# Early loading of the first attention bias tiles, with small reorderings in the modulation, expert tail, spare-block and final stages

A Trainium2 kernel in raw Bass, reviewed for correctness before it was run.

## The reference

~~~python
import jax, jax.numpy as jnp
from jax import lax
import numpy as np
D_MODEL = 1024
BATCH = 1
SEQ = 1024
DEPTH = 1
GRID_W = 64
CTX_LEN = 256
D_MIX = 1024
D_FOURIER = 256
N_FOURIER_GROUPS = 4
FOURIER_GROUP = D_FOURIER // N_FOURIER_GROUPS
HEAD_DIM = 64
N_NA_HEADS = 12
D_NA = N_NA_HEADS * HEAD_DIM
NA_ROWS_MAX = 8
NA_COLS = 16
ROPE_THETA = 10000.0
N_GROUPS = 4
EXPERTS_PER_GROUP = 8
N_EXPERTS = N_GROUPS * EXPERTS_PER_GROUP
TOP_K = 2
D_EXPERT = 512
MOE_BLOCK = 128
N_MOD = 6
D_IN_PROJ = D_FOURIER + 3 * D_NA
EPS = 1e-6
kernel_name = "hymba_fnet_natten_hmoe_dit"
def rmsnorm(x, g):
    xf = x.astype(jnp.float32)
    r = lax.rsqrt(jnp.mean(xf * xf, axis=-1, keepdims=True) + EPS)
    return (xf * r * g.astype(jnp.float32)).astype(x.dtype)
def adaln(cond, w, b):
    mod = jax.nn.silu(cond) @ w + b
    return [m[:, None, :] for m in jnp.split(mod, N_MOD, axis=-1)]
def modulate(h, shift, scale):
    return h * (1.0 + scale) + shift
def fourier_mix(f, w_fmix):
    b, n, _ = f.shape
    fg = f.astype(jnp.float32).reshape(b, n, N_FOURIER_GROUPS, FOURIER_GROUP)
    fr = jnp.fft.fft2(fg, axes=(1, 3), norm="ortho").real
    return fr.reshape(b, n, D_FOURIER).astype(f.dtype) @ w_fmix
def _rotate(x, pos):
    half = x.shape[-1] // 2
    inv = ROPE_THETA ** (-jnp.arange(half, dtype=jnp.float32) / half)
    ang = pos.astype(jnp.float32)[:, None] * inv[None, :]
    cos = jnp.cos(ang)[None, :, None, :]
    sin = jnp.sin(ang)[None, :, None, :]
    x1, x2 = x[..., :half], x[..., half:]
    return jnp.concatenate([x1 * cos - x2 * sin, x1 * sin + x2 * cos], axis=-1)
def axial_rope(x):
    n = x.shape[1]
    t = jnp.arange(n)
    row, col = t // GRID_W, t % GRID_W
    xf = x.astype(jnp.float32)
    r = HEAD_DIM // 2
    out = jnp.concatenate([_rotate(xf[..., :r], row), _rotate(xf[..., r:], col)], axis=-1)
    return out.astype(x.dtype)
def neighbourhood_attention(q, k, v, k_ctx, v_ctx, rpb):
    b, n, h, hd = q.shape
    rows = n // GRID_W
    ks_r = min(NA_ROWS_MAX, rows)
    scale = HEAD_DIM ** -0.5
    qr = axial_rope(q).reshape(b, rows, GRID_W, h, hd)
    kg = axial_rope(k).reshape(b, rows, GRID_W, h, hd)
    vg = v.reshape(b, rows, GRID_W, h, hd)
    qp = q.reshape(b, rows, GRID_W, h, hd)
    r = jnp.arange(rows)
    row_start = jnp.clip(r - ks_r // 2, 0, rows - ks_r)
    row_idx = row_start[:, None] + jnp.arange(ks_r)[None, :]
    k_blk = kg[:, row_idx]
    v_blk = vg[:, row_idx]
    s_loc = jnp.einsum('brqhd,brkwhd->bhrqkw', qr, k_blk,
                       preferred_element_type=jnp.float32) * scale
    cidx = jnp.arange(GRID_W)
    col_start = jnp.clip(cidx - NA_COLS // 2, 0, GRID_W - NA_COLS)
    col_valid = (cidx[None, :] >= col_start[:, None]) & (cidx[None, :] < col_start[:, None] + NA_COLS)
    dr = row_idx - r[:, None] + (NA_ROWS_MAX - 1)
    dc = jnp.clip(cidx[None, :] - cidx[:, None] + (NA_COLS - 1), 0, 2 * NA_COLS - 2)
    bias = rpb[:, dr[:, None, :, None], dc[None, :, None, :]]
    s_loc = s_loc + bias[None].astype(jnp.float32)
    s_loc = jnp.where(col_valid[None, None, None, :, None, :], s_loc, jnp.finfo(jnp.float32).min)
    s_loc = s_loc.reshape(b, h, rows, GRID_W, ks_r * GRID_W)
    s_ctx = jnp.einsum('brqhd,blhd->bhrql', qp, k_ctx,
                       preferred_element_type=jnp.float32) * scale
    p = jax.nn.softmax(jnp.concatenate([s_loc, s_ctx], axis=-1), axis=-1)
    n_loc = ks_r * GRID_W
    p_loc = p[..., :n_loc].reshape(b, h, rows, GRID_W, ks_r, GRID_W).astype(v.dtype)
    p_ctx = p[..., n_loc:].astype(v.dtype)
    out = (jnp.einsum('bhrqkw,brkwhd->brqhd', p_loc, v_blk)
           + jnp.einsum('bhrql,blhd->brqhd', p_ctx, v_ctx))
    return out.reshape(b, n, h * hd)
def context_attention(q, k, v):
    b, l, h, hd = q.shape
    s = jnp.einsum('blhd,bmhd->bhlm', q, k, preferred_element_type=jnp.float32) * (HEAD_DIM ** -0.5)
    p = jax.nn.softmax(s, axis=-1).astype(v.dtype)
    return jnp.einsum('bhlm,bmhd->blhd', p, v).reshape(b, l, h * hd)
def hierarchical_moe(h2, w_rg, w_re, w_gate, w_up, w_down):
    n, d = h2.shape
    lg = (h2 @ w_rg).astype(jnp.float32)
    pg = jax.nn.softmax(lg, axis=-1)
    g_sel = jnp.argmax(lg, axis=-1)
    le = (h2 @ w_re).astype(jnp.float32).reshape(n, N_GROUPS, EXPERTS_PER_GROUP)
    le_sel = jnp.take_along_axis(le, g_sel[:, None, None], axis=1)[:, 0]
    pe = jax.nn.softmax(le_sel, axis=-1)
    top_w, top_i = lax.top_k(pe, TOP_K)
    top_w = top_w / jnp.sum(top_w, axis=-1, keepdims=True)
    gate = top_w * jnp.take_along_axis(pg, g_sel[:, None], axis=1)
    eid = g_sel[:, None] * EXPERTS_PER_GROUP + top_i
    m = n * TOP_K
    e_flat = eid.reshape(-1)
    tok_flat = jnp.repeat(jnp.arange(n, dtype=jnp.int32), TOP_K)
    gate_flat = gate.reshape(-1)
    order = jnp.argsort(e_flat)
    e_s, tok_s, gate_s = e_flat[order], tok_flat[order], gate_flat[order]
    counts = jnp.bincount(e_flat, length=N_EXPERTS)
    starts = jnp.cumsum(counts) - counts
    pcounts = ((counts + MOE_BLOCK - 1) // MOE_BLOCK) * MOE_BLOCK
    pends = jnp.cumsum(pcounts)
    pstarts = pends - pcounts
    dest = pstarts[e_s] + (jnp.arange(m) - starts[e_s])
    n_blocks = -(-m // MOE_BLOCK) + N_EXPERTS
    p_slots = n_blocks * MOE_BLOCK
    slot_tok = jnp.zeros((p_slots,), jnp.int32).at[dest].set(tok_s)
    slot_gate = jnp.zeros((p_slots,), jnp.float32).at[dest].set(gate_s)
    block_expert = jnp.minimum(
        jnp.searchsorted(pends, jnp.arange(n_blocks) * MOE_BLOCK, side='right'), N_EXPERTS - 1)
    xs = h2[slot_tok].reshape(n_blocks, MOE_BLOCK, d)
    def expert_block(args):
        xb, e = args
        return (jax.nn.silu(xb @ w_gate[e]) * (xb @ w_up[e])) @ w_down[e]
    ys = lax.map(expert_block, (xs, block_expert)).reshape(p_slots, d)
    ys = ys * slot_gate[:, None].astype(ys.dtype)
    return jnp.zeros((n, d), h2.dtype).at[slot_tok].add(ys)
def setup_inputs(seed: int = 0) -> dict:
    key = jax.random.key(seed)
    ks = jax.random.split(key, 20)
    f32 = jnp.float32
    nrm = lambda k, shape, s: jax.random.normal(k, shape, f32) * s
    return {
        "x": nrm(ks[0], (BATCH, SEQ, D_MODEL), 1.0),
        "c": nrm(ks[1], (BATCH, D_MODEL), 1.0),
        "ctx": nrm(ks[2], (BATCH, CTX_LEN, D_MODEL), 1.0),
        "c_ctx": nrm(ks[3], (D_MODEL,), 1.0),
        "w_ada": nrm(ks[4], (DEPTH, D_MODEL, N_MOD * D_MODEL), 0.5 * D_MODEL ** -0.5),
        "b_ada": nrm(ks[5], (DEPTH, N_MOD * D_MODEL), 0.02),
        "g_norm1": 1.0 + nrm(ks[6], (DEPTH, D_MODEL), 0.05),
        "w_in": nrm(ks[7], (DEPTH, D_MODEL, D_IN_PROJ), D_MODEL ** -0.5),
        "w_fmix": nrm(ks[8], (DEPTH, D_FOURIER, D_FOURIER), D_FOURIER ** -0.5),
        "rpb": nrm(ks[9], (DEPTH, N_NA_HEADS, 2 * NA_ROWS_MAX - 1, 2 * NA_COLS - 1), 0.2),
        "g_out": 1.0 + nrm(ks[10], (DEPTH, D_MIX), 0.05),
        "w_out": nrm(ks[11], (DEPTH, D_MIX, D_MODEL), D_MIX ** -0.5),
        "g_norm2": 1.0 + nrm(ks[12], (DEPTH, D_MODEL), 0.05),
        "w_router_group": nrm(ks[13], (DEPTH, D_MODEL, N_GROUPS), D_MODEL ** -0.5),
        "w_router_expert": nrm(ks[14], (DEPTH, D_MODEL, N_EXPERTS), D_MODEL ** -0.5),
        "w_gate": nrm(ks[15], (DEPTH, N_EXPERTS, D_MODEL, D_EXPERT), D_MODEL ** -0.5),
        "w_up": nrm(ks[16], (DEPTH, N_EXPERTS, D_MODEL, D_EXPERT), D_MODEL ** -0.5),
        "w_down": nrm(ks[17], (DEPTH, N_EXPERTS, D_EXPERT, D_MODEL), D_EXPERT ** -0.5),
        "g_final": 1.0 + nrm(ks[18], (D_MODEL,), 0.05),
    }
def reference(x, c, ctx, c_ctx, w_ada, b_ada, g_norm1, w_in, w_fmix, rpb, g_out, w_out, g_norm2,
              w_router_group, w_router_expert, w_gate, w_up, w_down, g_final):
    b, n, d = x.shape
    l = ctx.shape[1]
    xc = ctx
    q_end = D_FOURIER + D_NA
    k_end = D_FOURIER + 2 * D_NA
    for i in range(DEPTH):
        last = i == DEPTH - 1
        sh1, sc1, gt1, sh2, sc2, gt2 = adaln(c, w_ada[i], b_ada[i])
        csh1, csc1, cgt1, csh2, csc2, cgt2 = adaln(c_ctx[None, :], w_ada[i], b_ada[i])
        h = modulate(rmsnorm(x, g_norm1[i]), sh1, sc1)
        hc = modulate(rmsnorm(xc, g_norm1[i]), csh1, csc1)
        p = h @ w_in[i]
        pc = hc @ w_in[i]
        q = p[..., D_FOURIER:q_end].reshape(b, n, N_NA_HEADS, HEAD_DIM)
        k = p[..., q_end:k_end].reshape(b, n, N_NA_HEADS, HEAD_DIM)
        v = p[..., k_end:].reshape(b, n, N_NA_HEADS, HEAD_DIM)
        kc = pc[..., q_end:k_end].reshape(b, l, N_NA_HEADS, HEAD_DIM)
        vc = pc[..., k_end:].reshape(b, l, N_NA_HEADS, HEAD_DIM)
        f_out = fourier_mix(p[..., :D_FOURIER], w_fmix[i])
        na_out = neighbourhood_attention(q, k, v, kc, vc, rpb[i])
        y = jnp.concatenate([rmsnorm(f_out, g_out[i][:D_FOURIER]),
                             rmsnorm(na_out, g_out[i][D_FOURIER:])], axis=-1) @ w_out[i]
        x = x + gt1 * y
        if not last:
            qc = pc[..., D_FOURIER:q_end].reshape(b, l, N_NA_HEADS, HEAD_DIM)
            fc_out = fourier_mix(pc[..., :D_FOURIER], w_fmix[i])
            nac_out = context_attention(qc, kc, vc)
            yc = jnp.concatenate([rmsnorm(fc_out, g_out[i][:D_FOURIER]),
                                  rmsnorm(nac_out, g_out[i][D_FOURIER:])], axis=-1) @ w_out[i]
            xc = xc + cgt1 * yc
        h2 = modulate(rmsnorm(x, g_norm2[i]), sh2, sc2)
        moe = hierarchical_moe(h2.reshape(b * n, d), w_router_group[i], w_router_expert[i],
                               w_gate[i], w_up[i], w_down[i]).reshape(b, n, d)
        x = x + gt2 * moe
        if not last:
            h2c = modulate(rmsnorm(xc, g_norm2[i]), csh2, csc2)
            moec = hierarchical_moe(h2c.reshape(b * l, d), w_router_group[i], w_router_expert[i],
                                    w_gate[i], w_up[i], w_down[i]).reshape(b, l, d)
            xc = xc + cgt2 * moec
    return rmsnorm(x, g_final)
_drawn_inputs = setup_inputs
def setup_inputs(seed=0):
    import zlib
    import numpy as np
    out = dict(_drawn_inputs(seed))
    spreads = {}
    factors = {'g_norm1': 3.441, 'rpb': 3.594, 'g_out': 3.268, 'g_norm2': 2.883}
    for name, (base, spread) in spreads.items():
        noise = np.random.default_rng([zlib.crc32(name.encode()), seed]).standard_normal(out[name].shape)
        drawn = base * np.exp(spread * noise) if base else spread * noise
        out[name] = __import__('jax').numpy.asarray(drawn.astype(out[name].dtype))
    for name, factor in factors.items():
        out[name] = (out[name] * factor).astype(out[name].dtype)
    return out
~~~

## The kernel before

This version passed the check below.

Parts that the change does not touch are left out, as marked.

~~~python
from contextlib import ExitStack
import numpy as np
import concourse.bass as bass
from concourse import mybir
F32 = mybir.dt.float32
F32R = mybir.dt.float32r
BF16 = mybir.dt.bfloat16
I32 = mybir.dt.int32
ALU = mybir.AluOpType
ACT = mybir.ActivationFunctionType
AX = mybir.AxisListType
P = 128
D = 1024
KD = D // P
N = 1024
NT = N // P
L = 256
GW = 64
HD = 64
NH = 12
HP = NH // 2
DF = 256
DN = NH * HD
NG = 4
NE = 32
EPG = NE // NG
DE = 512
KE = DE // P
EPS = 1e-6
QR, QC, KR, KC = 8, 16, 12, 32
LOC = KR * KC
KEYS = LOC + L
COL0 = [0, 8, 24, 32]
NEG = -1.0e30
LOWEST = -3.0e38
START = 1
CAP = P
OVB = 16
RC = 224
CHUNKS, CHUNK = 6, 2048
RING = 4
SPLITS = 5
WHALVES = 3
LISTED = 27
AWAKE = 32
NORMS = [(0, 2), (2, 2), (4, 3), (7, 1)]
# ... lines 47 to 65 left out
class Mem:
    def __init__(self, nc, stack):
        self.nc, self.stack = nc, stack
    def sb(self, name, shape, dt=F32):
        return self.stack.enter_context(self.nc.sbuf_tensor(name, shape, dt))
    def ps(self, name, shape, dt=F32):
        return self.stack.enter_context(self.nc.psum_tensor(name, shape, dt))
    def sem(self, name):
        return self.stack.enter_context(self.nc.semaphore(name))
def halves_of(x):
    return x.rearrange("p (c n) -> p c n", c=2)
def first_tiles(nc, m, a, s):
    with ExitStack() as stack:
# ... lines 79 to 92 left out
        with nc.Block(no_gpsimd_drain=True) as block:
            @block.sync
            def _(sp):
# ... lines 96 to 101 left out
                for k in range(KD):
                    if k >= 4:
                        sp.wait_ge(multiplied, k - 3)
                    sp.dma_start(s.raw[k % 4][:], a.w_ada[k * P:(k + 1) * P, 0:2 * D]).then_inc(w_in[k % 4], 16)
                    if k == 5:
                        load_weights(sp, a, s, 0)
# ... lines 108 to 159 left out
            def _(pe):
# ... lines 161 to 173 left out
                for k in range(KD):
                    if k >= 4:
                        pe.wait_ge(moved_a if k % 2 == 0 else moved_v, k // 2 - 1)
                    for i in range(2):
                        last = pe.transpose(p_t[k % 4][:, i * P:(i + 1) * P], s.x1[:, i, k * P:(k + 1) * P], s.ident[:])
# ... lines 179 to 187 left out
def squares(act, s, junk, g):
# ... lines 189 to 192 left out
    pair = slice(2 * g, 2 * g + 2)
    act.activation(s.root0[:, pair], s.ss0[:, pair], ACT.Sqrt, scale=1.0 / D, bias=s.epsb[:, 0:1]).then_inc(s.rooted, 1)
def inverse_roots(dve, c, s, g):
    pair = slice(2 * g, 2 * g + 2)
# ... lines 197 to 200 left out
def scale_row(engine, s, i):
    x = token_tile(s, i)
    if i % 2 == 0:
        engine.wait_ge(s.inverted, i // 2 + 1)
        engine.activation(x, x, ACT.Copy, scale=s.rstd0[:, i:i + 1]).then_inc(s.normed, 1)
    else:
        engine.tensor_scalar(x, x, s.rstd0[:, i:i + 1], None, ALU.mult).then_inc(s.normed, 1)
def newton(dve, c, r, ss, tmp, width, n=None):
    rr, tt, sq = (r[:], tmp[:], ss[:]) if n is None else (r, tmp, ss)
    c.step(dve.tensor_tensor(tt, rr, rr, ALU.mult))
    c.step(dve.tensor_scalar(sq, sq, 1.0 / width, EPS, ALU.mult, ALU.add))
# ... lines 212 to 215 left out
    return x[:, q % WHALVES, :]
def raw_chunk(s, c):
    return s.home[:] if c == 0 else s.raw[(c - 1) % 2][:]
def raw_half(s, q):
    return raw_chunk(s, q // 2)[:, (q % 2) * (CHUNK // 2):(q % 2 + 1) * (CHUNK // 2)]
def wait_weights(engine, s, c):
    if c == 0:
        engine.wait_ge(s.w0_in, 16)
    else:
        engine.wait_ge(s.w_in[(c - 1) % 2], 16 * ((c - 1) // 2 + 1))
def load_weights(sp, a, s, c):
    src = a.w_chunks[c].rearrange("p k n -> p (k n)")
    sp.dma_start(raw_chunk(s, c), src).then_inc(s.w0_in if c == 0 else s.w_in[(c - 1) % 2], 16)
def load_pair(sp, a, s, hp):
    sp.dma_start(s.heads[hp % 2], a.qk_rows[hp]).then_inc(s.qk_in[hp % 2], 16)
def load_values(sp, a, s, hp, j):
    for g in range(4):
        src = a.v_rows[g * 4 * GW:(g + 1) * 4 * GW, hp * P:(hp + 1) * P]
        src = src.rearrange("(r c) n -> r c n", c=GW)[:, COL0[j]:COL0[j] + KC, :]
        sp.dma_start(s.vh[:, 4 * j + g, :], src).then_inc(s.v_in[j], 16)
def project(nc, m, a, s):
    VC, QC0, FC = 3, 3, 3 + HP
    ITEMS = [10] * VC + [5] * HP + [4]
    FIRST = [sum(ITEMS[:c]) for c in range(len(ITEMS) + 1)]
    with ExitStack() as stack:
        t = Mem(nc, stack)
        junk = t.sb("junk2", [P, D], BF16)
        vrow = [t.sb(f"v_row{b}", [P, 2, 256]) for b in range(2)]
        ab = t.sb("ab", [P, 2, 2 * DF])
        const = t.sb("four_c", [P, 1024])
        tmp = t.sb("tmp2", [P, KD])
# ... lines 247 to 251 left out
        kcon = [vrow[b][:, 0, :] for b in range(2)]
        wa = [s.raw[2 + b][:].rearrange("p (k n) -> p k n", k=2) for b in range(2)]
        acc = [s.home[:, b * D:(b + 1) * D] for b in range(2)]
        ft = s.home[:].rearrange("p (c n) -> p c n", c=2)
        gg = s.x1[:, 0:2, :].rearrange("p a (b n) -> p (a b) n", b=2)
        dft = [s.raw[1][:, b * N:(b + 1) * N].rearrange("p (n c m) -> p n c m", n=NT // 2, c=2) for b in range(2)]
        half = N // 2
        plus, minus = (s.raw[0][:, w * N:(w + 1) * N].rearrange("p (c n) -> p c n", c=2) for w in range(2))
        p_a = [t.ps(f"p_a{b}", [P, 512]) for b in range(3)]
        p_f = [t.ps(f"p_f{b}", [P, 512]) for b in range(4)]
# ... lines 262 to 274 left out
        AB, G = 2, 6
# ... lines 276 to 280 left out
        PAIRS = NT // 2 + 1
        V_OUT = [16 * ((VC * PAIRS + 1 - b) // 2) for b in range(2)]
# ... lines 283 to 288 left out
        with nc.Block(no_gpsimd_drain=True) as block:
            @block.sync
            def _(sp):
# ... lines 292 to 327 left out
                for p in range(HP):
                    if p >= 1 and QC0 + p + 2 <= FC:
                        weights(QC0 + p + 2)
                    if p >= 1:
# ... lines 332 to 335 left out
                    sp.dma_start(dft[b], a.dft[b].rearrange("(n p) c m -> p n c m", p=P)).then_inc(dft_in[b], 16)
                store_keys(HP - 1)
                sp.wait_ge(accs, 32)
                for b in range(2):
                    sp.wait_ge(v_out[b], V_OUT[b])
                for j in range(4):
                    load_values(sp, a, s, 0, j)
                sp.wait_ge(plain_out, 16 * HP)
                for w in range(2):
                    sp.wait_ge(turned_out[w], 16 * HP)
                    sp.wait_ge(context_out[w], 16 * (HP // 2))
                load_pair(sp, a, s, 0)
                for i in range(2, NT):
                    sp.wait_ge(four, G + i - 1)
                    sp.dma_start(dft[i % 2], a.dft[i].rearrange("(n p) c m -> p n c m", p=P)).then_inc(dft_in[i % 2], 16)
            @block.gpsimd
            def _(pool):
                pool.memset(middle, 0.0).then_inc(folded, 1)
                pool.wait_ge(folded, 1)
                for c in range(2):
                    wait_moved(pool, FIRST[FC] + 2 * c + 1)
                    fwd, back = ft[:, c, 1:half], ft[:, c, half + 1:N][:, ::-1]
                    pool.tensor_tensor(plus[:, c, 1:half], fwd, back, ALU.add).then_inc(folded, 1)
                    pool.tensor_tensor(minus[:, c, 1:half], fwd, back, ALU.subtract).then_inc(folded, 1)
                    pool.tensor_copy(plus[:, c, 0:1], ft[:, c, 0:1]).then_inc(folded, 1)
                    pool.memset(minus[:, c, 0:1], 0.0).then_inc(folded, 1)
                    pool.tensor_copy(middle[:, c, 0:1], ft[:, c, half:half + 1]).then_inc(folded, 1)
            @block.scalar
            def _(act):
                def modulate(g):
                    sh, sc = (0, 1) if g < 4 else (2, 3)
                    for r in range(2):
                        if g >= 1:
                            act.wait_ge(turned, 4 * (g - 1) + 2 * r + 1)
                            act.wait_ge(x_low, 2 * (g - 1) + r + 1)
                        for e in range(2):
                            k = 4 * r + e
                            src = p_f[2 * r][:, e * 256:(e + 1) * 256] if g >= 1 else s.mod[:, k, :]
                            act.activation(s.mod[:, k, :], src, ACT.Identity,
                                           scale=s.cols[:, sc, k:k + 1], bias=s.cols[:, sh, k:k + 1]).then_inc(mod_a, 1)
                    for r in range(2):
                        act.wait_ge(mod_a, 4 * g + 2 * r + 2)
                        act.wait_ge(mod_v, 4 * g + 2 * r + 2)
                        act.activation(s.x_high[:, 4 * r:4 * r + 4, g * 256:(g + 1) * 256], s.mod[:, 4 * r:4 * r + 4, :], ACT.Copy).then_inc(x_high, 1)
                def tokens(g):
                    squares(act, s, junk, g)
                    scale_row(act, s, 2 * g)
                def split(q):
                    c = q // 2
                    wait_weights(act, s, c)
                    if q % 2 == 0 and c >= 2:
                        act.wait_ge(done, FIRST[c - 1])
                    if q % 2 == 1:
                        act.wait_ge(half_used, c)
                    act.activation(half_chunk(s, s.w_high2, q), raw_half(s, q), ACT.Copy).then_inc(s.half_high, 1)
                def store_values(c, j):
                    pair = PAIRS * c + j
                    wait_moved(act, FIRST[c] + 2 * j + 1)
                    dst = a.v_rows[2 * j * P:(2 * j + 2) * P, c * 256:(c + 1) * 256]
                    act.dma_start(dst.rearrange("(t p) n -> p t n", p=P), vrow[pair % 2][:]).then_inc(v_out[pair % 2], 16)
                def value(c, i):
                    m = FIRST[c] + i
# ... lines 398 to 429 left out
                def fourier(u):
                    act.wait_ge(four, u + 1)
                    src = p_f[u % 2]
                    if u < AB:
# ... lines 434 to 484 left out
            def _(dve):
# ... lines 486 to 512 left out
                def modulation(u):
# ... lines 514 to 516 left out
                    for k in (2 * (u % 4), 2 * (u % 4) + 1):
                        dst, cc = acc[j % 2], s.cond[:, k:k + 1]
                        if k == 0:
                            if j >= 2:
                                dve.wait_ge(modsum, j - 1)
                            dve.tensor_scalar(dst, wa[u % 2][:, k % 2, :], cc, None, ALU.mult).then_inc(accs, 1)
                        else:
                            dve.wait_ge(accs, n)
                            dve.scalar_tensor_tensor(dst, wa[u % 2][:, k % 2, :], cc, dst, ALU.mult, ALU.add).then_inc(accs, 1)
                        n += 1
                def modulation_out(j):
# ... lines 528 to 531 left out
                    else:
                        dst = {0: s.gate1, 1: s.shift2, 3: s.gate2}[j]
                        dve.tensor_tensor(dst[:], p_m[:, 0:KD], s.vcol[:, 8 * (2 + j):8 * (3 + j)], ALU.add).then_inc(modmoved, 1)
                def rope_of(p, w):
                    cos, sin = (ropeq, rope)[w][:, 0, :], (ropeq, rope)[w][:, 1, :]
# ... lines 537 to 588 left out
            def _(pe):
# ... lines 590 to 635 left out
                def fourier(u):
# ... lines 637 to 642 left out
                    elif u < G:
                        i = u - AB
                        pe.wait_ge(folded, 11)
                        rows = slice(i * P, (i + 1) * P)
                        for c in range(2):
# ... lines 648 to 653 left out
                    else:
# ... lines 655 to 657 left out
                        for n in range(NT // 2):
                            for c in range(2):
                                last = pe.matmul(dst[:, 0:DF], dft[i % 2][:, n, c, :], gg[:, n, c * DF:(c + 1) * DF],
                                                 start=(n + c == 0), stop=(n == NT // 2 - 1 and c == 1))
                    last.then_inc(four, 1)
                value(0, 0)
                value(0, 1)
# ... lines 665 to 681 left out
                for p in range(HP):
                    c = QC0 + p
                    for g in range(4):
                        channels(c, g, g // 2, slice((g % 2) * 512, (g % 2 + 1) * 512))
                        if g == 2 and p in (0, 2):
                            modulation_sum(2 + p // 2)
                    channels(c, 4, 1, slice(N, N + L))
# ... lines 689 to 692 left out
def attention(nc, m, a, s):
    TILES = tile_order()
    STEPS = HP * NT
    with ExitStack() as stack:
# ... lines 697 to 699 left out
        kc = [head(b, 3 * N, L) for b in range(2)]
        square = s.raw[1][:, 0:512]
        vh, table = s.vh, s.low_home[:, 0:NT * N].rearrange("p (i n) -> p i n", i=NT)
        wo = s.arena[:, 0:KD * D].rearrange("p (k n) -> p k n", k=KD)
        prob = [t.sb(f"prob{b}", [P, 2, KEYS]) for b in range(2)]
        probt = [t.sb(f"probt{b}", [P, 2 * KEYS + P]) for b in range(2)]
        top = [t.sb(f"top{b}", [P, 2]) for b in range(2)]
        rsum = [t.sb(f"rsum{b}", [P, 2]) for b in range(2)]
        rinv, spread = [t.sb(f"rinv{b}", [P, 2]) for b in range(2)], [s.spread[:, b * P:(b + 1) * P] for b in range(2)]
        p_s = t.ps("p_s", [P, 3 * 512])
        p_t = t.ps("p_tr", [P, 3 * 512])
        p_o = [t.ps(f"p_o{b}", [P, 512]) for b in range(2)]
        v_in, tab_in, zeroed, c_in = s.v_in, [t.sem(f"tab_in{g}") for g in range(2)], t.sem("zeroed"), t.sem("c_in3")
        scored, biased, exped, inverted, turned, pt_act, pt_dve, weighted, normed, squared, summed = (t.sem(n) for n in (
            "scored", "biased", "exped", "inverted", "turned", "pt_act", "pt_dve", "weighted", "normed3", "squared3", "summed3"))
        def spots(n):
            half, j = TILES[n % NT]
            return n // NT, 4 * half + j, half, j
        def nat_part(hp, g):
            return s.nat[:, hp, :].rearrange("p (h n) -> p h n", h=2)[:, :, 2 * g * P:2 * (g + 1) * P]
        with nc.Block() as block:
            @block.sync
            def _(sp):
                def tables(hp, i):
                    for h in range(2):
                        c0 = h * (LOC + L)
                        sp.dma_start(table[:, i, c0:c0 + LOC], a.bias[2 * hp + h, i]).then_inc(tab_in[i // 4], 16)
                tables(0, 0)
                sp.dma_start(s.vctx[:], a.v_rows[N:N + L, :].rearrange("(c p) n -> p c n", p=P)).then_inc(c_in, 16)
                for i in range(1, NT):
                    tables(0, i)
                load_pair(sp, a, s, 1)
                sp.dma_start(wo, a.w_out.rearrange("(k p) n -> p k n", p=P)).then_inc(s.wo_in, 16)
                for n in range(STEPS):
                    hp, i = divmod(n, NT)
                    if hp + 1 < HP:
                        sp.wait_ge(biased, 2 * (n + 1))
                        tables(hp + 1, i)
                    if i == 0 and 0 < hp and hp + 1 < HP:
                        load_pair(sp, a, s, hp + 1)
                    if i in (3, 5, 7) and hp + 1 < HP:
                        sp.wait_ge(weighted, n - 1)
                        load_values(sp, a, s, hp + 1, (i - 3) // 2)
                    if i == 1 and 0 < hp:
                        sp.wait_ge(weighted, n - 1)
                        load_values(sp, a, s, hp, 3)
            @block.gpsimd
            def _(pool):
                pool.memset(table[:, :, LOC:LOC + L], 0.0).then_inc(zeroed, 1)
                pool.memset(s.acc, 0.0).then_inc(zeroed, 1)
                pool.wait_ge(zeroed, 2)
# ... lines 751 to 761 left out
            def _(act):
# ... lines 763 to 779 left out
                for n in range(STEPS + 2):
                    if 1 <= n <= STEPS:
                        move_turned(n - 1)
                    if n < STEPS:
                        for h in range(2):
                            act.wait_ge(biased, 2 * n + h + 1)
                            act.activation(prob[n % 2][:, h, :], prob[n % 2][:, h, :], ACT.Exp, bias=top[n % 2][:, h:h + 1], scale=-1.0,
                                           accum_out=rsum[n % 2][:, h:h + 1]).then_inc(exped, 1)
                    if n >= 6 and (n - 2) % 4 == 0:
                        u = (n - 2) // 4 - 1
                        gain(u // 2, u % 2)
                gain(HP - 1, 1)
            @block.vector
            def _(dve):
                c = s.chain.on(dve)
                def bias(n):
                    hp, i = divmod(n, NT)
                    dve.wait_ge(scored, 2 * n + 2)
                    if n >= 2:
                        dve.wait_ge(turned, 2 * (n - 1))
                    for h in range(2):
                        if i % 4 == 0 and h == 0:
                            dve.wait_ge(zeroed, 2)
                            dve.wait_ge(tab_in[i // 4], 128 * (hp + 1))
                        scores = p_s[:, P:P + KEYS] if h == 0 else p_s[:, P + KEYS:P + 2 * KEYS]
                        terms = table[:, i, 0:KEYS] if h == 0 else table[:, i, LOC:LOC + KEYS]
                        dve.tensor_tensor_reduce(prob[n % 2][:, h, :], scores, terms, -1.0, -LOWEST, ALU.add, ALU.min,
                                                 top[n % 2][:, h:h + 1]).then_inc(biased, 1)
                def move_turned(n):
                    dve.wait_ge(turned, 2 * n + 2)
                    if n >= 2:
                        dve.wait_ge(weighted, n - 1)
                        dve.wait_ge(normed, n - 1)
                    dve.tensor_copy(probt[n % 2][:, 512:2 * KEYS + P], p_t[:, 512:2 * KEYS + P]).then_inc(pt_dve, 1)
                def invert(n):
                    dve.wait_ge(exped, 2 * n + 2)
                    c.step(dve.reciprocal(rinv[n % 2][:], rsum[n % 2][:]))
                    dve.tensor_copy(spread[n % 2].rearrange("p (h d) -> p h d", h=2),
                                    rinv[n % 2][:].unsqueeze(2).to_broadcast([P, 2, HD])).then_inc(inverted, 1)
                def normalise(n):
                    hp, i, half, j = spots(n)
                    dve.wait_ge(weighted, n + 1)
                    dve.wait_ge(pt_dve, n + 1)
                    dve.tensor_tensor(s.nat[:, hp, i * P:(i + 1) * P], p_o[n % 2][:, 0:P], probt[n % 2][:, 2 * KEYS:2 * KEYS + P],
                                      ALU.mult).then_inc(normed, 1)
                for n in range(STEPS + 2):
                    if n < STEPS:
                        bias(n)
                    if 1 <= n <= STEPS:
                        move_turned(n - 1)
# ... lines 830 to 834 left out
            def _(pe):
# ... lines 836 to 856 left out
                def turn(n):
# ... lines 858 to 869 left out
                    pe.wait_ge(inverted, n + 1)
                    pe.transpose(p_t[:, 2 * KEYS:2 * KEYS + P], spread[b], s.ident[:]).then_inc(turned, 1)
                def weigh(n):
                    hp, i, half, j = spots(n)
# ... lines 874 to 901 left out
def mix_and_route(nc, m, a, s):
    RUNS = 5
    with ExitStack() as stack:
# ... lines 905 to 947 left out
        with nc.Block(no_gpsimd_drain=True) as block:
# ... lines 949 to 970 left out
            def _(pool):
# ... lines 972 to 978 left out
                for d in range(2):
                    pool.tensor_tensor(code[:, :, d, :], one_e.rearrange("p (k e) -> p k e", e=NE),
                                       digits[:, 2 * NT * d:2 * NT * (d + 1)].unsqueeze(2).to_broadcast([P, 2 * NT, NE]), ALU.mult).then_inc(coded, 1)
                pool.wait_ge(listed_ok, 2)
                for b in range(2):
# ... lines 984 to 988 left out
            def _(act):
# ... lines 990 to 996 left out
                def norm_x(n):
# ... lines 998 to 1000 left out
                    act.wait_ge(rooted2, 2 * n + 1)
                    act.activation(root[:, 2, n:n + 1], ss[:, 2, n:n + 1], ACT.Sqrt, scale=1.0 / D, bias=epsb[:, 0:1]).then_inc(rooted2, 1)
                def store_x(n):
                    act.wait_ge(scaled2, n + 1)
# ... lines 1005 to 1011 left out
                act.wait_ge(sums_ok, 2)
                act.activation(root[:, 0:2, :], ss[:, 0:2, :], ACT.Sqrt, bias=epsb[:, 0:1]).then_inc(rooted, 1)
                move(0)
                move(1)
# ... lines 1016 to 1043 left out
            def _(dve):
# ... lines 1045 to 1118 left out
                def bc(x, n):
                    return x.unsqueeze(2).to_broadcast([P, NT, n])
                def first_match(dst, values, top, d):
                    n = values.shape[2]
                    step(tt(key[:, :, 0:n], values, bc(top, n), ALU.is_equal))
# ... lines 1124 to 1288 left out
class OverTables:
    STEPS = 80
    def __init__(self, s, x):
# ... lines 1292 to 1299 left out
        self.wide = free
    def halve(self, c, tt, dst, x, n):
        while n > 2:
            n //= 2
            c.step(tt(x[:, :, 0:n], x[:, :, 0:n], x[:, :, n:2 * n], ALU.add))
        c.step(tt(dst, x[:, :, 0], x[:, :, 1], ALU.add))
    def passed(self, c, tt, ts, dst, x, n, compare):
        flag = self.wide[:, 0:n]
        c.step(ts(dst, x, float(CAP), None, compare))
# ... lines 1309 to 1359 left out
class ExpertSems:
    def __init__(self, t, s):
# ... lines 1362 to 1366 left out
        self.h_high, self.h_low, self.y_ok = t.sem("h_high_ok"), t.sem("h_low_ok"), t.sem("y_ok")
def load_chunk(sp, a, raw, loaded, e, j):
    if j < 4:
        src = (a.w_gate, a.w_up)[j // 2][e].rearrange("(p k) n -> p k n", p=P)[:, 4 * (j % 2):4 * (j % 2) + 4, :]
    else:
        src = a.w_down[e].rearrange("(p k) n -> p k n", p=P)[:, 2 * (j - 4):2 * (j - 4) + 2, :]
    sp.dma_start(raw[:, :].rearrange("p (k n) -> p k n", k=src.shape[1]), src).then_inc(loaded, 16)
def every(x, k, count):
    return x.rearrange("p (q k) -> p k q", k=count)[:, k, :]
def chunk_order():
# ... lines 1377 to 1379 left out
    return order, {chunk: i for i, chunk in enumerate(order)}
def products(pe, dst, high, low, w_high, w_low, start, stop):
    pe.matmul(dst, high, w_high, start=start, stop=False)
    pe.matmul(dst, high, w_low, start=False, stop=False)
# ... lines 1384 to 1391 left out
def main_experts(nc, t, a, s, x, q):
# ... lines 1393 to 1398 left out
    with nc.Block(no_gpsimd_drain=True) as block:
# ... lines 1400 to 1443 left out
        def _(act):
            def split(n, j):
                i = place[n, j]
                act.wait_ge(loaded[j], 16 * (n + 1))
                if i >= SPLITS:
                    act.wait_ge(used, i - SPLITS + 1)
                act.activation(x.high[i % SPLITS][:], x.raw[j][:, :], ACT.Copy).then_inc(high_ok, 1)
            def x_split(n):
                act.wait_ge(x_turned, n + 1)
# ... lines 1453 to 1474 left out
                    split(n - 1, 4)
                act.wait_ge(used, place[n, 1] + 1)
                if n >= 1:
                    act.wait_ge(h_ok, n)
                act.activation(x.silu, x.p_g[:], ACT.Silu).then_inc(silu_ok, 1)
                if n >= 1:
                    split(n - 1, 5)
                if n >= 2:
                    move_y(n - 2)
                if n + 1 < NE:
                    split(n + 1, 0)
                    x_split(n + 1)
                    split(n + 1, 1)
                    split(n + 1, 2)
            split(NE - 1, 4)
            h_split(NE - 1)
            split(NE - 1, 5)
            move_y(NE - 2)
            move_y(NE - 1)
        @block.vector
        def _(dve):
            c = s.chain.on(dve)
            def split(n, j):
                i = place[n, j]
                dve.wait_ge(high_ok, i + 1)
                dve.tensor_tensor(x.low[i % SPLITS][:], x.raw[j][:, :], x.high[i % SPLITS][:], ALU.subtract).then_inc(low_ok, 1)
            def x_split(n):
                dve.wait_ge(x_high, n + 1)
                dve.tensor_tensor(x.x_low[:], x.p_x[:], x.x_high[:], ALU.subtract).then_inc(x_low, 1)
            def h_split(n):
                dve.wait_ge(h_high, n + 1)
                dve.tensor_tensor(x.h_low[:], x.p_h[:], x.h_high[:], ALU.subtract).then_inc(h_low, 1)
# ... lines 1507 to 1589 left out
                    downs(n - 1)
                pe.wait_ge(h_ok, n + 1)
                if n >= 1:
                    pe.wait_ge(h_low, n)
                for k in range(KE):
                    last = pe.transpose(x.p_h[:, k, :], every(x.h, k, KE), s.ident[:])
                last.then_inc(h_turned, 1)
            downs(NE - 1)
def spare_blocks(nc, t, a, s, x, q):
    picked, freed, passed = t.sem("picked"), t.sem("freed"), t.sem("passed5")
    def each(engine, body):
        count = engine.value_load(s.blocks[0:1, OVB:OVB + 1], min_val=0, max_val=OVB)
        with engine.If(count > 0):
            with engine.Fori(0, count) as n:
                body(n)
    with nc.Block() as block:
        @block.sync
        def _(sp):
            def body(n):
                e = sp.value_load(s.blocks[0:1, bass.ds(n, 1)], min_val=0, max_val=NE - 1)
                for j in range(CHUNKS):
                    load_chunk(sp, a, x.raw[j], q.loaded[j], e, j)
                sp.wait_ge(freed, n + 1)
                sp.sem_inc(passed, 1)
            each(sp, body)
        @block.gpsimd
        def _(pool):
            def pick(n, dst, src, count):
                pool.tensor_copy(dst[:], src[:, bass.ds(n, 1)]).then_inc(picked, 1)
                pool.wait_ge(picked, n * 2 + count)
                pool.sem_inc(passed, 1)
# ... lines 1621 to 1652 left out
        def _(pe):
            def body(n):
# ... lines 1655 to 1659 left out
                for j in range(4):
                    pe.wait_ge(q.loaded[j], (n + NE + 1) * 16)
                    for i in range(4):
                        k = 4 * (j % 2) + i
                        last = pe.matmul((x.p_g, x.p_u)[j // 2][:], x.x_whole[:, k, :], x.raw[j][:, i * DE:(i + 1) * DE],
                                         start=(k == 0), stop=(k == KD - 1))
                    if j % 2 == 1:
# ... lines 1667 to 1672 left out
                for j in (4, 5):
                    pe.wait_ge(q.loaded[j], (n + NE + 1) * 16)
                    for h in range(2):
                        for i in range(2):
                            k = 2 * (j - 4) + i
                            last = pe.matmul(x.p_y[:, h, :], x.h_whole[:, k, :], x.raw[j][:, i * D + h * 512:i * D + (h + 1) * 512],
                                             start=(k == 0), stop=(k == KE - 1))
                last.then_inc(q.used, 1)
            each(pe, body)
def finish(nc, a, s):
    with ExitStack() as stack:
# ... lines 1684 to 1686 left out
        gated = [t.sb(f"gated{b}", [P, D]) for b in range(2)]
        gains, gate2 = t.sb("gains", [P, D]), t.sb("gate2_rows", [P, D])
        epsb = t.sb("epsb6", [P, 1])
        ss, root, rstd, tmp = (t.sb(n, [P, NT]) for n in ("ss6", "root6", "rstd6", "tmp6"))
        p_s = [t.ps(f"p_s6{b}", [P, 2, 512]) for b in range(2)]
        p_g, p_w = t.ps("p_g6", [P, 2, 512]), t.ps("p_w6", [P, 512])
        y_in = [t.sem(f"y_in{b}") for b in range(NT)]
        g_in, consts, spread, spread_ok, diags = t.sem("g_in"), t.sem("consts6"), t.sem("spread"), t.sem("spread_ok"), t.sem("diags")
        gathered, added, rooted, scaled, stored = (t.sem(n) for n in ("gathered6", "added6", "rooted6", "scaled6", "stored"))
        halves = lambda x: x.rearrange("p (c n) -> p c n", c=2)
        with nc.Block() as block:
            @block.sync
            def _(sp):
                for i in range(NT):
                    src = a.y_rows.rearrange("(c n) d -> n c d", c=2)[i * P:(i + 1) * P]
                    sp.dma_start(yy[i][:], src).then_inc(y_in[i], 16)
                sp.dma_start(gains[:], a.g_final.to_broadcast([P, D])).then_inc(g_in, 16)
                for i in range(NT):
                    sp.wait_ge(scaled, i + 1)
                    sp.dma_start(a.out[i * P:(i + 1) * P, :], s.x1[:, i, :]).then_inc(stored, 16)
                sp.wait_ge(stored, 16 * NT)
            @block.gpsimd
            def _(pool):
                pool.memset(epsb[:], EPS).then_inc(consts, 1)
            @block.tensor
            def _(pe):
                for k in range(KD):
                    last = pe.transpose(p_g[:, k // 4, (k % 4) * P:(k % 4 + 1) * P], s.gate2[:, k:k + 1].to_broadcast([P, P]), s.ident[:])
                last.then_inc(spread, 1)
                for k in range(AWAKE):
                    pe.transpose(p_w[:, (k % 4) * P:(k % 4 + 1) * P], s.ident[:], s.ident[:])
                for i in range(1, NT):
# ... lines 1719 to 1727 left out
            def _(act):
# ... lines 1729 to 1731 left out
                for i in range(NT):
                    act.wait_ge(added, 2 * (i + 1))
                    act.activation(yy[i][:, 0, :], s.x1[:, i, :], ACT.Square, accum_out=ss[:, i:i + 1]).then_inc(rooted, 1)
                    for g, (t0, n) in enumerate(NORMS):
                        if i == t0 + n - 1:
                            act.wait_ge(rooted, t0 + n + g)
                            act.activation(root[:, t0:t0 + n], ss[:, t0:t0 + n], ACT.Sqrt, scale=1.0 / D, bias=epsb[:, 0:1]).then_inc(rooted, 1)
            @block.vector
            def _(dve):
# ... lines 1741 to 1756 left out
                def scale(g):
# ... lines 1758 to 1762 left out
                    if g == 0:
                        dve.wait_ge(g_in, 16)
                    for i in range(t0, t0 + n):
                        x1 = s.x1[:, i, :]
                        dve.scalar_tensor_tensor(x1, x1, rstd[:, i:i + 1], gains[:], ALU.mult, ALU.mult).then_inc(scaled, 1)
                for i in range(1, NT):
                    for k in range(2):
# ... lines 1770 to 1781 left out
def build(nc, arrays, out):
    a = Arrays(arrays)
    a.out = out
    a.h_rows = nc.dram_tensor("h_rows", (N, D), F32).ap()
    a.y_rows = nc.dram_tensor("y_rows", (2 * N, D), F32).ap()
    a.v_rows = nc.dram_tensor("v_rows", (N + L, DN), F32).ap()
    a.qk_rows = nc.dram_tensor("qk_rows", (HP, P, 3 * N + L), F32).ap()
    with ExitStack() as stack:
# ... lines 1790 to 1795 left out
        s.scale2 = m.sb("scale2", [P, KD])
        s.shift2 = m.sb("shift2", [P, KD])
        s.gate1, s.gate2 = m.sb("gate1", [P, KD]), m.sb("gate2", [P, KD])
        s.ss = m.sb("ss4", [P, 3, NT])
        s.wo_in = m.sem("wo_in")
        s.chain = Counter(None, m.sem("dve_chain"))
        s.blocks = m.sb("blocks", [1, OVB + 1], I32)
        s.x1 = m.sb("x1", [P, NT, D])
        s.gates, s.token, s.row = m.sb("gates", [P, 2, NT]), m.sb("token", [P, NE], I32), m.sb("row", [P, NE], I32)
        s.loaded, s.gathered = [m.sem(f"loaded{j}") for j in range(CHUNKS)], [m.sem(f"gathered{b}") for b in range(2)]
        s.raw = [m.sb(f"raw{r}", [P, CHUNK]) for r in range(RING)]
        flat = s.x1[:].rearrange("p a b -> p (a b)")
        s.heads = [flat[:, (1 - b) * 4 * D:(1 - b) * 4 * D + 3 * N + L] for b in range(2)]
        s.vh = s.raw[2][:].rearrange("p (g n) -> p g n", g=16)
        s.fout = s.raw[3][:].rearrange("p (i n) -> p i n", i=NT)
        s.qk_in, s.v_in = [m.sem(f"qk_in{b}") for b in range(2)], [m.sem(f"v_in{j}") for j in range(4)]
        with ExitStack() as begin:
            b = Mem(nc, begin)
            s.mod, s.home = b.sb("mod", [P, KD, 2 * P]), b.sb("home", [P, CHUNK])
            s.x_high, s.x_low = (b.sb(n, [P, KD, N + L], F32R) for n in ("tokens_high", "tokens_low"))
            s.w_high2, s.w_low2 = (b.sb(n, [P, WHALVES, CHUNK // 2], F32R) for n in ("half_high", "half_low"))
            s.cols, s.epsb = b.sb("cols", [P, 4, KD]), b.sb("epsb", [P, 1])
            s.ss0, s.root0, s.rstd0, s.tmp0 = (b.sb(n, [P, NT + 2]) for n in ("ss0", "root0", "rstd0", "tmp0"))
            s.x_in, s.w0_in, s.w_in = [b.sem(f"x_in{g}") for g in range(5)], b.sem("w0_in"), [b.sem(f"w_in{r}") for r in range(2)]
            s.half_high, s.half_low = b.sem("half_high_ok"), b.sem("half_low_ok")
            s.squared, s.rooted, s.inverted, s.normed = (b.sem(n) for n in ("squared0", "rooted0", "inverted0", "normed0"))
            first_tiles(nc, b, a, s)
            project(nc, b, a, s)
        s.arena = m.sb("arena", [P, KD * (N + L)])
        part = lambda first, n: s.arena[:, first * 512:(first + n) * 512]
        s.xg, s.late_raw = [part(0, 2), part(2, 2)], [part(4, 4), part(8, 4)]
        s.y5, s.silu5, s.h5, s.keep = [part(12, 2), part(14, 2)], part(16, 1), part(17, 1), part(18, 2)
        with ExitStack() as mixer:
            mm = Mem(nc, mixer)
            s.vctx, s.nat = mm.sb("vctx", [P, 2, DN]), mm.sb("nat", [P, HP, N])
# ... lines 1831 to 1842 left out
HEAD_ORDER = np.arange(HD).reshape(2, 2, HD // 4).swapaxes(0, 1).reshape(-1)
# ... lines 1844 to 1864 left out
def shape_constants():
# ... lines 1866 to 1879 left out
    ch = np.tile(HEAD_ORDER, 2)
# ... lines 1881 to 1887 left out
    r[:, 0:64] = np.tile(np.arange(EPG, 0, -1), NT)
# ... lines 1889 to 1911 left out
def kernel(**inputs):
# ... lines 1913 to 1916 left out
    aps = {k[3:]: nc.dram_tensor(k, v.shape, mybir.dt.from_np(v.dtype), kind="ExternalInput").ap() for k, v in arrays.items()}
    out = nc.dram_tensor("out", (N, D), F32, kind="ExternalOutput").ap()
# ... lines 1919 to 1922 left out
~~~

## The change

The first two relative-position bias tiles of the first head pair are fetched while the Fourier stage is still running, into `s.raw[0]`, which is idle once the folded halves have been consumed. Attention can then start its first steps without waiting for tables that can only be loaded after the projection's memory is released. The change also lets ScalarE cast each half of the modulated tokens as soon as it is ready, casts the last down-projection chunk before the last hidden block, skips a GpSimd drain after the spare blocks, and issues the final gains load earlier.

~~~diff
--- before.py
+++ after.py
@@ -227,8 +227,12 @@
     src = a.w_chunks[c].rearrange("p k n -> p (k n)")
     sp.dma_start(raw_chunk(s, c), src).then_inc(s.w0_in if c == 0 else s.w_in[(c - 1) % 2], 16)
 def load_pair(sp, a, s, hp):
     sp.dma_start(s.heads[hp % 2], a.qk_rows[hp]).then_inc(s.qk_in[hp % 2], 16)
+def load_bias(sp, a, dst, hp, i, sem):
+    for h in range(2):
+        c0 = h * (LOC + L)
+        sp.dma_start(dst[:, c0:c0 + LOC], a.bias[2 * hp + h, i]).then_inc(sem, 16)
 def load_values(sp, a, s, hp, j):
     for g in range(4):
         src = a.v_rows[g * 4 * GW:(g + 1) * 4 * GW, hp * P:(hp + 1) * P]
         src = src.rearrange("(r c) n -> r c n", c=GW)[:, COL0[j]:COL0[j] + KC, :]
@@ -347,8 +351,10 @@
                 load_pair(sp, a, s, 0)
                 for i in range(2, NT):
                     sp.wait_ge(four, G + i - 1)
                     sp.dma_start(dft[i % 2], a.dft[i].rearrange("(n p) c m -> p n c m", p=P)).then_inc(dft_in[i % 2], 16)
+                    if i < 4:
+                        load_bias(sp, a, s.first_bias[i - 2], 0, i - 2, s.first_in)
             @block.gpsimd
             def _(pool):
                 pool.memset(middle, 0.0).then_inc(folded, 1)
                 pool.wait_ge(folded, 1)
@@ -359,8 +365,12 @@
                     pool.tensor_tensor(minus[:, c, 1:half], fwd, back, ALU.subtract).then_inc(folded, 1)
                     pool.tensor_copy(plus[:, c, 0:1], ft[:, c, 0:1]).then_inc(folded, 1)
                     pool.memset(minus[:, c, 0:1], 0.0).then_inc(folded, 1)
                     pool.tensor_copy(middle[:, c, 0:1], ft[:, c, half:half + 1]).then_inc(folded, 1)
+                pool.wait_ge(four, G)
+                for i in range(2):
+                    pool.memset(s.first_bias[i][:, LOC:LOC + L], 0.0).then_inc(folded, 1)
+                pool.wait_ge(folded, 13)
             @block.scalar
             def _(act):
                 def modulate(g):
                     sh, sc = (0, 1) if g < 4 else (2, 3)
@@ -372,9 +382,8 @@
                             k = 4 * r + e
                             src = p_f[2 * r][:, e * 256:(e + 1) * 256] if g >= 1 else s.mod[:, k, :]
                             act.activation(s.mod[:, k, :], src, ACT.Identity,
                                            scale=s.cols[:, sc, k:k + 1], bias=s.cols[:, sh, k:k + 1]).then_inc(mod_a, 1)
-                    for r in range(2):
                         act.wait_ge(mod_a, 4 * g + 2 * r + 2)
                         act.wait_ge(mod_v, 4 * g + 2 * r + 2)
                         act.activation(s.x_high[:, 4 * r:4 * r + 4, g * 256:(g + 1) * 256], s.mod[:, 4 * r:4 * r + 4, :], ACT.Copy).then_inc(x_high, 1)
                 def tokens(g):
@@ -720,14 +729,11 @@
         with nc.Block() as block:
             @block.sync
             def _(sp):
                 def tables(hp, i):
-                    for h in range(2):
-                        c0 = h * (LOC + L)
-                        sp.dma_start(table[:, i, c0:c0 + LOC], a.bias[2 * hp + h, i]).then_inc(tab_in[i // 4], 16)
-                tables(0, 0)
+                    load_bias(sp, a, table[:, i, :], hp, i, tab_in[i // 4])
                 sp.dma_start(s.vctx[:], a.v_rows[N:N + L, :].rearrange("(c p) n -> p c n", p=P)).then_inc(c_in, 16)
-                for i in range(1, NT):
+                for i in range(2, NT):
                     tables(0, i)
                 load_pair(sp, a, s, 1)
                 sp.dma_start(wo, a.w_out.rearrange("(k p) n -> p k n", p=P)).then_inc(s.wo_in, 16)
                 for n in range(STEPS):
@@ -797,13 +803,18 @@
                     dve.wait_ge(scored, 2 * n + 2)
                     if n >= 2:
                         dve.wait_ge(turned, 2 * (n - 1))
                     for h in range(2):
-                        if i % 4 == 0 and h == 0:
+                        if hp == 0 and i == 0 and h == 0:
+                            dve.wait_ge(s.first_in, 64)
+                        elif hp == 0 and i == 2 and h == 0:
                             dve.wait_ge(zeroed, 2)
-                            dve.wait_ge(tab_in[i // 4], 128 * (hp + 1))
+                            dve.wait_ge(tab_in[0], 64)
+                        elif i % 4 == 0 and h == 0:
+                            dve.wait_ge(tab_in[i // 4], 128 * (hp + 1) - (64 if i == 0 else 0))
+                        bias_tile = s.first_bias[i] if hp == 0 and i < 2 else table[:, i, :]
                         scores = p_s[:, P:P + KEYS] if h == 0 else p_s[:, P + KEYS:P + 2 * KEYS]
-                        terms = table[:, i, 0:KEYS] if h == 0 else table[:, i, LOC:LOC + KEYS]
+                        terms = bias_tile[:, 0:KEYS] if h == 0 else bias_tile[:, LOC:LOC + KEYS]
                         dve.tensor_tensor_reduce(prob[n % 2][:, h, :], scores, terms, -1.0, -LOWEST, ALU.add, ALU.min,
                                                  top[n % 2][:, h:h + 1]).then_inc(biased, 1)
                 def move_turned(n):
                     dve.wait_ge(turned, 2 * n + 2)
@@ -1486,10 +1497,10 @@
                     x_split(n + 1)
                     split(n + 1, 1)
                     split(n + 1, 2)
             split(NE - 1, 4)
+            split(NE - 1, 5)
             h_split(NE - 1)
-            split(NE - 1, 5)
             move_y(NE - 2)
             move_y(NE - 1)
         @block.vector
         def _(dve):
@@ -1601,9 +1612,9 @@
         count = engine.value_load(s.blocks[0:1, OVB:OVB + 1], min_val=0, max_val=OVB)
         with engine.If(count > 0):
             with engine.Fori(0, count) as n:
                 body(n)
-    with nc.Block() as block:
+    with nc.Block(no_gpsimd_drain=True) as block:
         @block.sync
         def _(sp):
             def body(n):
                 e = sp.value_load(s.blocks[0:1, bass.ds(n, 1)], min_val=0, max_val=NE - 1)
@@ -1699,9 +1710,10 @@
             def _(sp):
                 for i in range(NT):
                     src = a.y_rows.rearrange("(c n) d -> n c d", c=2)[i * P:(i + 1) * P]
                     sp.dma_start(yy[i][:], src).then_inc(y_in[i], 16)
-                sp.dma_start(gains[:], a.g_final.to_broadcast([P, D])).then_inc(g_in, 16)
+                    if i == 1:
+                        sp.dma_start(gains[:], a.g_final.to_broadcast([P, D])).then_inc(g_in, 16)
                 for i in range(NT):
                     sp.wait_ge(scaled, i + 1)
                     sp.dma_start(a.out[i * P:(i + 1) * P, :], s.x1[:, i, :]).then_inc(stored, 16)
                 sp.wait_ge(stored, 16 * NT)
@@ -1807,8 +1819,9 @@
         flat = s.x1[:].rearrange("p a b -> p (a b)")
         s.heads = [flat[:, (1 - b) * 4 * D:(1 - b) * 4 * D + 3 * N + L] for b in range(2)]
         s.vh = s.raw[2][:].rearrange("p (g n) -> p g n", g=16)
         s.fout = s.raw[3][:].rearrange("p (i n) -> p i n", i=NT)
+        s.first_bias, s.first_in = [s.raw[0][:, b * N:(b + 1) * N] for b in range(2)], m.sem("first_in")
         s.qk_in, s.v_in = [m.sem(f"qk_in{b}") for b in range(2)], [m.sem(f"v_in{j}") for j in range(4)]
         with ExitStack() as begin:
             b = Mem(nc, begin)
             s.mod, s.home = b.sb("mod", [P, KD, 2 * P]), b.sb("home", [P, CHUNK])
~~~

## The check

The check is the build for the chip, then a run in the instruction-level simulator with its race detector on. The run must end, and the outputs must be finite and agree with the reference within bounds. The ways it can end:

A. it passes
B. a data race: two accesses to the same memory (SBUF, PSUM or DRAM) that nothing orders, a PSUM bank conflict among them
C. a semaphore race: a wait that different increments can meet, or an increment or clear that is not ordered with a wait and can change what the wait sees
D. deadlock or hang: instructions wait on each other for ever, whether the build finds the cycle, the simulator stops, or the run times out
E. NaN or inf turns up in an output or on the way
F. wrong values: finite, but they differ from the reference by more than the check allows
G. a read of memory that was never written or still holds another tile's data, or an access out of bounds
H. the build refuses the kernel: no space, an operand or instruction that the hardware rules do not allow, or a check of the builder such as low-precision accumulation
I. the chip stops the program with an error

## The review, before the run

**First bias buffers (`s.raw[0]`).** `plus` and `minus` fill `raw[0]`. PE reads them in Fourier units 2 to 5, and each unit adds one to `four`.
- GpSimd clears columns 384:640 after `pool.wait_ge(four, G)`, where G is 6, so all four units are finished.
- SP loads columns 0:384 and 640:1024 after `four` reaches 7 or 8. The two writers touch disjoint columns.
- `folded` reaches 1 + 10 + 2 = 13. PE's wait for 11 comes before `four` can reach 6, so the two new increments cannot satisfy it.
- `pool.wait_ge(folded, 13)` completes the memsets before a block exit that has no GpSimd drain.
- `first_in` receives four DMAs, 64 in all, and DVE waits for 64.
- The shown attention code uses `raw[1]` and `raw[2]`. Apart from `s.first_bias`, no shown line of attention touches `raw[0]`, although the definitions of `s.acc` and `s.spread` are hidden.

**Layout.** Head 0 reads 0:640 and head 1 reads 384:1024, the same as a table row.

**Bias semaphore `tab_in[0]`.** This deserves the least trust. Before the change, DVE waited at the first step of the pair for all 128 increments. SP could issue `tables(1, 0)` only after `biased` reached 2, which came after that wait. No later load could therefore contribute to it.

Now `tab_in[0]` gets 64 from tiles (0,2) and (0,3), and DVE first waits on it at step 2 with `dve.wait_ge(tab_in[0], 64)`. Steps 0 and 1 wait only on `first_in`. SP's loop still runs `sp.wait_ge(biased, 2 * (n + 1))` and then `tables(hp + 1, i)`:
- After step 0, `biased` is 2 and SP issues tile (1,0), adding 32 to `tab_in[0]`.
- After step 1, `biased` is 4 and SP issues tile (1,1), adding another 32.

Both can be in flight before the wait at step 2, and nothing orders them after it. Up to 128 increments can therefore compete for a threshold of 64. The (1,0) and (1,1) loads alone could meet it, as could a mix with one of the first-pair tiles, while `table[:, 2, :]` is incomplete.

Early issue on the same SP queue does not close this. The Trainium skill's DMA page says completion is not FIFO per issuing engine, and that DMAs in flight sharing a semaphore can fill each other's count. The likely timing favours the old tiles and the values may come out right, but the wait has no unique set of increments behind it. A race detector should object, with an unordered read of the table as the related consequence.

**Later `tab_in` counts.** For hp ≥ 1 and i = 0 the threshold is 128·(hp+1) − 64, the exact total. `tab_in[1]` still gets 128 per pair. At those waits, loads for the following pair have not yet been issued to that semaphore.

**`zeroed`.** The wait moves to step 2, which is the first read of `table`. The first two tiles use the project-stage memsets. This is safe.

**Modulation.** After half r of group g, ScalarE has made 4g+2r+2 increments of `mod_a`, matching its wait. Half 0 needs DVE's half 0, and no shown dependency runs back from ScalarE's half 1. No deadlock is visible.

**Expert tail.** From the visible order, chunk (31,5) needs a split slot freed by (31,2), which does not depend on `h_split(31)`. Moving the split earlier closes no cycle, and `high_ok` still counts in chunk order.

**Spare blocks.** Visible picks wait on `picked`. The completion waits for GpSimd DMAs are in hidden lines, so removing the drain leaves a smaller doubt about rows read by `finish`.

**Final stage.** `gains` keeps its own semaphore `g_in`, so issuing that load earlier is safe.

**Shapes and numerics.** No arithmetic, dtype or PSUM layout changes. The last expert's split only changes order.

Chances: A 0.11, B 0.08, C 0.74, D 0.02, E 0.01, F 0.01, G 0.01, H 0.01, I 0.01.
Forecast: C

## The result

The version failed with a semaphore race.

~~~text
SemaphoreRace: DVE (I-3805) waits for semaphore $178 tab_in0 >= 64, which can be met by SP (I-3093) (incremented it to 16), SP (I-3094) (incremented it to 32), SP (I-3095) (incremented it to 48), SP (I-3096) (incremented it to 64) and also by SP (I-3108) (incremented it to 80), SP (I-3109) (incremented it to 96), SP (I-3111) (incremented it to 112), SP (I-3112) (incremented it to 128): on hardware the wait may pass after either.
~~~

## The repair

A later version passed the same check. Against the failing version:

~~~diff
--- before.py
+++ after.py
@@ -733,19 +733,19 @@
                     load_bias(sp, a, table[:, i, :], hp, i, tab_in[i // 4])
                 sp.dma_start(s.vctx[:], a.v_rows[N:N + L, :].rearrange("(c p) n -> p c n", p=P)).then_inc(c_in, 16)
                 for i in range(2, NT):
                     tables(0, i)
                 load_pair(sp, a, s, 1)
                 sp.dma_start(wo, a.w_out.rearrange("(k p) n -> p k n", p=P)).then_inc(s.wo_in, 16)
                 for n in range(STEPS):
                     hp, i = divmod(n, NT)
                     if hp + 1 < HP:
-                        sp.wait_ge(biased, 2 * (n + 1))
+                        sp.wait_ge(biased, 2 * max(n + 1, 3))
                         tables(hp + 1, i)
                     if i == 0 and 0 < hp and hp + 1 < HP:
                         load_pair(sp, a, s, hp + 1)
                     if i in (3, 5, 7) and hp + 1 < HP:
                         sp.wait_ge(weighted, n - 1)
                         load_values(sp, a, s, hp + 1, (i - 3) // 2)
                     if i == 1 and 0 < hp:
                         sp.wait_ge(weighted, n - 1)
                         load_values(sp, a, s, hp, 3)
~~~

## Why

The fault lies in how the change splits the counts of `tab_in[0]` while SP's prefetch condition stays as it was.

Before the change, SP loaded all four tiles (0,0) to (0,3) into `table`, with two DMAs of 16 each, giving 128 on `tab_in[0]`. DVE waited for 128 at step 0, ahead of its first increment of `biased`. SP's loop waits for `biased` before it issues any load for the next pair, so nothing else could count towards that wait.

The change moves tiles (0,0) and (0,1) to `s.first_bias` and `s.first_in`. `tab_in[0]` now gets 64 from tiles (0,2) and (0,3). DVE meets `dve.wait_ge(tab_in[0], 64)` only at step 2. Step 0 waits on `first_in` instead and step 1 relies on that wait, so they can raise `biased` to 4 without any look at `tab_in[0]`.

SP's loop still has `sp.wait_ge(biased, 2 * (n + 1))` followed by `tables(hp + 1, i)`. At n = 0 it asks for 2 and issues tile (1,0). At n = 1 it asks for 4 and issues tile (1,1). Each tile adds 32 to `tab_in[0]`, since `i // 4` is 0. Both can be issued before DVE reaches its wait, and no line makes them follow it.

The message shows exactly these two groups:
- I-3093 to I-3096 raise the semaphore from 16 to 64. These are the four DMAs of tiles (0,2) and (0,3).
- Next in SP's code come the eight DMAs of tiles (0,4) to (0,7), `load_pair(sp, a, s, 1)`, the load of `wo` and the wait at n = 0. Those are eleven instructions, which fill I-3097 to I-3107.
- I-3108 and I-3109 are then tile (1,0), I-3110 is the wait at n = 1, and I-3111 and I-3112 are tile (1,1). They raise the count to 128.

The second group alone amounts to 64. The wait therefore does not say that tiles (0,2) and (0,3) have arrived, and step 3 relies on the same wait.

The repair is one line: `sp.wait_ge(biased, 2 * max(n + 1, 3))`. For n = 0 and n = 1 it now asks for 6. DVE's first increment in step 2 makes `biased` 5 and comes after its wait on `tab_in[0]`, and 6 is reached at the end of that step. When the loads of pair 1 are issued, DVE has already passed the wait, so at that wait the semaphore can only hold increments of tiles (0,2) and (0,3).

This is a cure, because it adds the missing order and hides nothing from the checker. From n = 2 on, the expression equals the old one. The later thresholds still fit: at the start of pair 1, DVE waits for 2 · 128 − 64 = 192, which is 64 plus the four tiles of pair 1. Tile (2,0) needs `biased` at 18, which is after that wait.

The modulation, expert tail, spare-block, final-stage and `first_bias` changes are all kept in the version that passed. The first four have nothing to do with this failure; the move of two tiles to `first_bias` is what split the counts, and it is kept with SP's condition tightened.

The evidence does not settle whether any value read in the failing run was wrong, since the check stopped at the semaphore. The cost of issuing tiles (1,0) and (1,1) later was not shown.

## On a chip

The fault could do harm on a chip: DVE could add bias tile (0,2) or (0,3) before all its bytes had landed and produce wrong attention scores without an error. This rests on the DMA page of the Trainium skill, which says that SP's DMAs need not complete in issue order and reports stale reads on trn2 where DMAs in flight shared one semaphore. How often it would happen here, with the old tiles issued well ahead of the new ones, is not run.

## The review in hindsight

The review named the fault, its cause and its letter. The deciding step was to ask what still ordered the next pair's loads behind DVE's wait once that wait had moved to step 2: "After step 0, `biased` is 2 and SP issues tile (1,0), adding 32 to `tab_in[0]`." It also refused the excuse of early issue on one queue. The eight instructions in the message are the four old and four new DMAs that it counted.

It left "a smaller doubt" about the drain removed after the spare blocks. The version that passed keeps that removal, so the check found nothing there.

## What to carry to other kernels

When a wait moves later, or its threshold drops because some loads went to another semaphore, list again every increment that can be issued before the wait. An order that came for free from the old position of the wait, such as a prefetch gated by progress made after it, may be gone. If another group of loads can count towards the same threshold, alone or mixed with the intended one, one cure is to hold that group back until the waiter has passed, as the repair did here, and another is to give each slot in flight its own semaphore, as the skill's DMA page advises. Early issue on the same queue is no substitute.
